# A change to a kernel

A Trainium2 kernel in raw Bass. Each change is traced through the code before it is run; then its result is given, and at the end why.

## The inputs

From the reference program:

~~~python
D_MODEL = 1024
BATCH = 1
SEQ = 256
DEPTH = 2
N_HEADS = 16
HEAD_DIM = D_MODEL // N_HEADS
N_KV_GROUPS = 4
HEADS_PER_GROUP = N_HEADS // N_KV_GROUPS
N_BRANCH = 3
CMP_LEN = 32
CMP_STRIDE = 16
CMP_HIDDEN = 4 * HEAD_DIM
SLC_LEN = 64
SLC_TOP_N = 16
WINDOW = 512
Q_BLOCK = 64
D_FF = 2816
CONV_WIDTH = 3
RMS_EPS = 1e-6
NEG_INF = -1e30
FORCE_SCORE = 1e30
GRID_W = 64
CTX_LEN = 256
N_MIXERS = 3
Q_BLOCK_2 = 128
ROPE_BASE = 10000.0
NORM_EPS = 1e-6
DIFF_DH = 64
DIFF_HEADS = D_MODEL // (2 * DIFF_DH)
GQA_DH = 128
GQA_HEADS = D_MODEL // GQA_DH
GQA_KV_HEADS = max(GQA_HEADS // 4, 1)
GQA_GROUP = GQA_HEADS // GQA_KV_HEADS
GLA_HEADS = 4
GLA_DK = D_MODEL // 2
GLA_DV = D_MODEL
GLA_DK_H = GLA_DK // GLA_HEADS
GLA_DV_H = GLA_DV // GLA_HEADS
GLA_GATE_RANK = 16
GLA_TAU = 16.0
GLA_CHUNK = 64
FFN_HIDDEN = ((8 * D_MODEL // 3 + 255) // 256) * 256
N_A = len(range(0, DEPTH, N_MIXERS))
N_B = len(range(1, DEPTH, N_MIXERS))
N_C = len(range(2, DEPTH, N_MIXERS))
def setup_inputs(seed=0):
    out = dict(first_inputs(seed))
    for name, value in second_inputs(seed + 1).items():
        if name != "x":
            out[name + "_2"] = value
    return out
def setup_inputs(seed=0):
    import zlib
    import numpy as np
    out = dict(_drawn_inputs(seed))
    spreads = {}
    factors = {'ada_b': 2.814,
     'kv_norm_g': 3.07,
     'kv_ada_b': 8.0,
     'cmp_pos': 3.199,
     'ada_b_2': 5.0,
     'norm1_g_2': 8.0,
     'norm2_g_2': 8.0,
     'diff_q_norm_2': 8.0,
     'diff_k_norm_2': 8.0,
     'diff_lambda_q1_2': 64.0,
     'diff_lambda_k1_2': 64.0,
     'diff_lambda_q2_2': 8.0,
     'diff_lambda_k2_2': 8.0,
     'diff_subln_2': 8.0,
     'gqa_q_norm_2': 8.0,
     'gqa_k_norm_2': 8.0}
    for name, (base, spread) in spreads.items():
        noise = np.random.default_rng([zlib.crc32(name.encode()), seed]).standard_normal(out[name].shape)
        drawn = base * np.exp(spread * noise) if base else spread * noise
        out[name] = jnp.asarray(drawn.astype(out[name].dtype))
    for name, factor in factors.items():
        out[name] = (out[name] * factor).astype(out[name].dtype)
    return out
~~~

## The kernel

This version passes the check below. Parts that the changes do not touch are left out, as marked.

~~~python
from contextlib import ExitStack, contextmanager
import concourse.bass as bass
import numpy as np
from concourse import mybir
F32 = mybir.dt.float32
F32R = mybir.dt.float32r
ALU = mybir.AluOpType
ACT = mybir.ActivationFunctionType
AX_X = mybir.AxisListType.X
P = 128
D = 1024
KC = D // P
SEQ = 256
FF = 2816
FC = FF // P
UNIT = 2048
WCOL = UNIT // KC
RING = 3
ADA_RING = 2
EPS = 1e-6
DH = 64
HEADS = 16
GROUPS = 4
R = HEADS // GROUPS
CMP_LEN, CMP_STRIDE = 32, 16
N_CMP = (SEQ - CMP_LEN) // CMP_STRIDE + 1
NB = GROUPS * N_CMP
MASKED = -1e30
GELU_SCALE = (2.0 / np.pi) ** 0.5
GRID_W = 64
LAMBDA_INIT = 0.2
AHEAD = 2
VEC_UNITS = 4
class Tally:
    def __init__(self, marks=None):
        self.known = marks
        self.marks = {}
        self.now = {}
    def done(self, ins, sem, label=None, by=1):
        ins.then_inc(sem, by)
        self.now[sem.name] = self.now.get(sem.name, 0) + by
        if label is not None:
            assert label not in self.marks, label
            self.marks[label] = self.now[sem.name]
    def at(self, label):
        return 1 if self.known is None else self.known[label]
def trace(nc, t, io, out, stop):
    ctx = ExitStack()
    with ctx:
        def sb(name, shape, dt=F32):
            return ctx.enter_context(nc.sbuf_tensor(name, shape, dt))
        def sem(name):
            return ctx.enter_context(nc.semaphore(name))
# ... lines 54 to 63 left out
        diag = sb("diag", [P, 2, 512])
        ident = sb("ident", [P, P])
        ones = sb("ones", [P, P])
        cols = sb("cols", [P, 512])
        modv = sb("modv", [P, 32, 16])
# ... lines 69 to 76 left out
        bank_all = ctx.enter_context(nc.psum_tensor("bank", [P, 8, 512], F32))
        bank = [bank_all[:, i, :] for i in range(8)]
# ... lines 79 to 97 left out
        pe_s = sem("pe_s")
        dve_s = sem("dve_s")
# ... lines 100 to 107 left out
        for name in ("ada_b", "kv_ada_b", "ada_b_2", "norm_g", "kv_norm_g", "norm1_g_2", "norm2_g_2",
# ... lines 109 to 112 left out
            if name == "cmp_pos":
                flat = flat.rearrange("a (r l) d -> (a r) (l d)", l=P // DH)
            elif r == 1:
                flat = flat.rearrange("(r q) -> r q", q=P)
            elif r == 2:
                flat = flat.rearrange("a (r q) -> (a r) q", q=P)
            elif r == 3:
                flat = flat.rearrange("a b (r q) -> (a b r) q", q=P)
            else:
# ... lines 122 to 126 left out
        def rv(v):
            return v if v < 17 else v + 1
        def bias_col(v):
            if v < 9:
                return col_at["ada_b"] + v * KC
            if v < 11:
                return col_at["kv_ada_b"] + (v - 9) * KC
            if v < 20:
                return col_at["ada_b"] + (v - 2) * KC
            return col_at["ada_b_2"] + (v - 20) * KC
        def ada_src(v):
            if v < 9:
                return io["ada_w"][0], v
            if v < 11:
                return io["kv_ada_w"], v - 9
            if v < 20:
                return io["ada_w"][1], v - 11
            return io["ada_w_2"][(v - 20) // 6], (v - 20) % 6
        def norm_col(layer, sub, which):
            return col_at["norm_g"] + ((layer * 3 + sub) * 2 + which) * KC
        plan = [("prologue",)]
        N = dict(unit=0, vec=3, chunk=0, bstep=0, silu=0, step=[0, 0, 0])
        def add(kind, w_in, w_out, T, nvec, v0, g_pre, g_post, weight, steps, parts, bsteps, Td=None):
            hb, slots = (2048, 0) if len(subs) in (4, 5, 6) else (0, 0 if (Td or T) == 512 else 2048)
            s = dict(n=len(subs), kind=kind, Td=Td or T, hb=hb, slots=slots, A=1 if len(subs) == 4 else 0, xb=0 if T == 256 and len(subs) not in (3, 4) else 4, cs=(1, 0) if kind == "diff" else (0, 1),
                     ks=[3, 4, 5, 6, 7, 0, 1, 2] if kind == "diff" else list(range(KC)), w_in=w_in, w_out=w_out, T=T, v=N["vec"], nvec=nvec, v0=v0, u=N["unit"], c=N["chunk"],
                     b=N["bstep"], sc=N["silu"], sb=list(N["step"]), g_pre=g_pre, g_post=g_post, weight=weight,
# ... lines 154 to 177 left out
        def x_mark(si, tt):
            prev = si - 1
            while prev >= 0 and (not subs[prev]["bsteps"] or tt >= subs[prev]["Td"] // P):
                prev -= 1
            return None if prev < 0 else (f"s{prev}", "x", tt, 1)
        n_units = subs[-1]["u"] + subs[-1]["units"] + subs[-1]["bsteps"]
        def for_steps(eng, s, f):
            f(0, None)
            with eng.Fori(1, 3) as i:
                f(0, i)
        def for_b(eng, s, f):
            if s["bsteps"] == FC // 2:
                for j in range(RING):
                    f(j, None)
                with eng.Fori(1, 3) as i:
                    for j in range(RING):
                        f(j, i)
                for j in range(3 * RING, s["bsteps"]):
                    f(j, None)
            else:
                for j in range(s["bsteps"]):
                    f(j, None)
        def y_bank(T, tt, h):
            return bank[(4 + 2 * tt + h) % 8]
        def unit_part(s, tag, n, q):
            return (w_used, s["u"] + n + 1) if q else (pe_s, t.at((tag, "pu", n)))
# ... lines 204 to 226 left out
            def tiles(w, n):
                return 2 if not w.diff and n < 4 else 4
            def out_bank(w, n, half):
                return bank[6 if not w.diff and n == 0 else 2 * (n % 2) + half]
            def nat(w, n):
                return mid[:, 8192 + n % 2 * D:8192 + n % 2 * D + w.tiles(n) * WCOL]
            def dest(w, n, c):
                return w.qT[:, 2 * n + c, :] if n < 4 else w.kT[:, 2 * (n - 4) + c, :]
            def tables(w, n):
                k = 0 if n < 4 else 1
                return (flat_gate[:, k * 1024:k * 1024 + 512], flat_gate[:, k * 1024 + 512:k * 1024 + 1024],
                        flat_diag[:, 512 + k * 256:768 + k * 256])
# ... lines 239 to 245 left out
        NEG_LAM = stat[:, 30:31]
        SUBLN = stat[:, 27:28]
        def gate_bank(s, h):
            return bank[h if s["kind"] in ("nsa", "gqa") else 6 + h]
        def wait_y(eng, s, tag, tt, h):
            if tt == s["Td"] // P - 1 and h == 1:
                eng.wait_ge(w_used, s["u"] + s["units"] + s["bsteps"])
            else:
                eng.wait_ge(pe_s, t.at((tag, "y", tt, h)))
        def upd(h):
            return mid[:, h * 512:(h + 1) * 512]
        def junk(h):
            return silu_t[:, h, :]
        def xn(tt):
            o = (2 + tt) * D if tt < 2 else (6 + tt) * D
            return mid[:, o:o + D]
        def h32(s, k, tt):
            o = D if tt and not s["A"] else 4 * D
            return mid[:, o + k * P:o + (k + 1) * P]
        def groups(s, tt):
            return ((0, 4), (4, 4)) if tt == 0 and not s["A"] else ((0, 1), (1, 1), (2, 2), (4, 2), (6, 2))
        def group_of(s, k, tt):
            return max(k0 for k0, n in groups(s, tt) if k0 <= k)
        def h32_group(s, k0, n, tt):
            o = D if tt and not s["A"] else 4 * D
            return mid[:, o + k0 * P:o + (k0 + n) * P].rearrange("p (k c) -> p k c", c=P)
        def h_group(buf, s, k0, n, tt):
            a = buf[:, s["hb"] + k0 * s["T"]:s["hb"] + (k0 + n) * s["T"]]
            return a.rearrange("p (k t) -> p k t", t=s["T"])[:, :, tt * P:(tt + 1) * P]
        def h32_pair(k):
            return mid[:, 6 * D + k * 256:6 * D + (k + 1) * 256].rearrange("p (t c) -> p t c", t=2)
        def xt(s, tt, k):
            return bank[(s["xb"] + 2 * tt + k // 4) % 8][:, k % 4 * P:(k % 4 + 1) * P]
        def xt_pair(c, k):
            z = (4 + 4 * c + k // 4) % 8
            return bank_all[:, z:z + 3:2, k % 4 * P:(k % 4 + 1) * P]
        def h_at(buf, s, k, tt, n=1):
            o = s["hb"] + k * s["T"] + tt * P
            return buf[:, o:o + n * P]
        def st(kind, tt, j):
            return norm_s[:, 4 * kind + tt, j:j + 1]
        def lo_mark(s, k, c=None):
            if s["T"] == 256:
                return (f"s{s['n']}", "lo", group_of(s, k, 1), 1)
            return (f"s{s['n']}", "lo", k, 1 if c is None else c)
        def early_half(s):
            return s is not None and s["kind"] == "diff"
        KEEP = FC * 256
        at = [KEEP]
        def keep(*shape):
            n = int(np.prod(shape))
            a = mid[:, at[0]:at[0] + n]
            at[0] += n
            return a
# ... lines 300 to 320 left out
        def _(sp):
            def load_unit(u, src, k, i=None, per=0, n=None):
                s = u % RING
                if u >= RING or i is not None:
                    sp.wait_ge(lo_done, u - RING + 1 + (0 if i is None else i * per))
                dst = stage[:, s, 0:k * (n or UNIT // k)].rearrange("p (k n) -> p k n", k=k)
                sp.dma_start(dst, src).then_inc(w_landed[s], 16)
            def load_vec(v, src, j, half, i=None):
                for q in (2 * half, 2 * half + 1):
                    n = rv(v) * VEC_UNITS + q
                    s = n % ADA_RING
                    if v == 27 and i is None:
                        sp.wait_ge(pe_s, t.at(("ada", "free")))
                    if n >= ADA_RING or i is not None:
                        sp.wait_ge(ada_used, n - ADA_RING + 1 + (0 if i is None else i * VEC_UNITS))
                    c0 = j * D if i is None else i * D + j * D
                    a = src[q * 2 * P:(q + 1) * 2 * P, bass.ds(c0, D)].rearrange("(k p) n -> p k n", p=P)
                    sp.dma_start(ada[:, s, :].rearrange("p (k n) -> p k n", k=2), a).then_inc(ada_landed[s], 16)
            def col_unit(w, c0):
                return w[:, bass.ds(c0, WCOL)].rearrange("(k p) n -> p k n", p=P)
            def row_unit(w, r0):
                return w[bass.ds(r0, 2 * P), :].rearrange("(k p) n -> p k n", p=P)
# ... lines 343 to 359 left out
            def load_cmp(kv):
                for q in range(2):
                    n = 17 * VEC_UNITS + 2 * kv + q
                    sp.wait_ge(ada_used, n - ADA_RING + 1)
                    src = io["cmp_w1"][kv][q * D:(q + 1) * D, :].rearrange("(c p) h -> p c h", p=P)
                    sp.dma_start(ada[:, n % ADA_RING, :].rearrange("p (c h) -> p c h", c=KC), src).then_inc(ada_landed[n % ADA_RING], 16)
            cmp_late = []
            late = []
            def single_vec(v):
                for w in late:
                    load_vec(w, *ada_src(w), 1)
                late.clear()
                if v is not None:
                    load_vec(v, *ada_src(v), 0)
                    late.append(v)
# ... lines 375 to 388 left out
            def b_units(s, u):
                def one_unit(j, i):
                    r0 = j * 2 * P if i is None else i * (RING * 2 * P) + j * 2 * P
                    load_unit(u + j, row_unit(s["w_out"], r0), 2, i, RING)
                    if j == 1 and i is None:
                        single_vec(None)
                for_b(sp, s, one_unit)
            for s in subs:
                u = s["u"]
                if s["kind"] == "ffn":
                    src, j0 = ada_src(s["v"]) if s["nvec"] else (None, 0)
                    def block3(k0, i):
                        for k in range(3):
                            c0 = k * WCOL if i is None else i * (3 * WCOL) + k * WCOL
                            c1 = FF + k * WCOL if i is None else i * (3 * WCOL) + (FF + k * WCOL)
                            load_unit(u + 2 * k, col_unit(s["w_in"], c0), KC, i, 6)
                            load_unit(u + 2 * k + 1, col_unit(s["w_in"], c1), KC, i, 6)
                            if i is None and cmp_late:
                                load_cmp(cmp_late.pop())
                            if k < 2 and s["nvec"]:
                                load_vec(s["v"], src, j0, k, i)
# ... lines 410 to 415 left out
                    b_units(s, u + 22)
                elif s["kind"] == "conv":
                    for k in range(4):
                        for part in (1, 2, 0):
# ... lines 420 to 422 left out
                    b_units(s, u)
                elif s["kind"] in ("kv", "nsa", "diff", "gqa"):
                    if s["kind"] in ("diff", "gqa"):
                        load_tables(s)
# ... lines 427 to 441 left out
        def _(pool):
            g = nc.gpsimd
            g.memset(ones[:, :], 1.0)
            t.done(g.memset(cond[:, :, :, :], 0.0), pool_s, "ones")
            t.done(g.memset(ident[:, :], 0.0), pool_s, "id0")
            pool.wait_ge(pool_s, t.at("id0"))
            t.done(g.affine_select(out=ident[:, :], in_=ident[:, :], compare_op=ALU.not_equal, fill=1.0, base=0,
                                   pattern=[[-1, P]], channel_multiplier=1), pool_s, "ident")
            t.done(g.memset(sel[:, :], 0.0), pool_s, "sel0")
            pool.wait_ge(pool_s, t.at("sel0"))
# ... lines 452 to 476 left out
            def lo(s, k0, n, tt):
                tag = f"s{s['n']}"
                pool.wait_ge(act_s, t.at((tag, "hi", k0, tt)))
                t.done(g.tensor_tensor(h_group(h_lo, s, k0, n, tt), h32_group(s, k0, n, tt),
                                       h_group(h_hi, s, k0, n, tt).bitcast(F32), ALU.subtract), pool_s, (tag, "lo", k0, tt))
            def lo_pair(s, k, c):
                tag = f"s{s['n']}"
                pool.wait_ge(act_s, t.at((tag, "hi", k, c)))
                hi = h_at(h_hi, s, k, 2 * c, 2).bitcast(F32).rearrange("p (t c) -> p t c", t=2)
                dst = h_at(h_lo, s, k, 2 * c, 2).rearrange("p (t c) -> p t c", t=2)
                t.done(g.tensor_tensor(dst, h32_pair(k), hi, ALU.subtract), pool_s, (tag, "lo", k, c))
# ... lines 488 to 497 left out
        def _(act):
            a = nc.scalar
            def split(n, i=None, per=0):
                if i is None and n >= n_units:
                    return
                s = n % RING
                k = 0 if i is None else i * per
                act.wait_ge(w_landed[s], 16 * (n // RING + 1) + (0 if i is None else i * (16 * per // RING)))
                if n >= RING or i is not None:
                    act.wait_ge(w_used, n - RING + 1 + k)
                a.copy(w_hi[:, s, :], stage[:, s, :]).then_inc(hi_done, 1)
            def mid_split(s, j, i=None, first=False):
                T = s["Td"]
# ... lines 511 to 515 left out
                if s["T"] == 512 and j == 0 and i is None:
                    act.wait_ge(w_used, u)
                elif j >= RING or i is not None:
                    act.wait_ge(w_used, u - RING + 1 + k)
                if s["kind"] == "diff" and j == 0:
                    act.wait_ge(act_s, t.at((f"s{s['n']}", "evo", 1)))
                elif s["kind"] == "nsa" and j == 0:
                    act.wait_ge(act_s, t.at((f"s{s['n']}", "evO", 5)))
                elif s["kind"] == "gqa" and j == 0:
                    act.wait_ge(act_s, t.at((f"s{s['n']}", "evO", 1)))
                elif s["kind"] not in ("ffn", "conv"):
                    act.wait_ge(act_s, t.at((f"s{s['n']}", "o")))
                elif i is None:
                    act.wait_ge(mid_done, s["c"] + (2 * j + 2 if j < RING else 2 * s["bsteps"]))
                a.copy(h_hi[:, o + slot * 2 * T:o + (slot + 1) * 2 * T], mid[:, bass.ds(c, 2 * T)]).then_inc(mhi_done, 1)
            def y_stats(s, tt):
                tag = f"s{s['n']}"
                if not s["post"]:
                    return
                for h in range(2):
                    wait_y(act, s, tag, tt, h)
                    t.done(a.activation(junk(h), y_bank(s["Td"], tt, h)[:, :], ACT.Square, accum_out=st(0, tt, h)),
                           act_s, (tag, "ss", tt, h))
                act.wait_ge(dve_s, t.at((tag, "mean0", tt)))
                act.wait_ge(act_s, t.at((tag, "ss", tt, 1)))
                t.done(a.activation(st(0, tt, 3), st(0, tt, 1), ACT.Sqrt, scale=1.0 / D, bias=st(0, tt, 2)), act_s, (tag, "root", tt))
# ... lines 542 to 559 left out
            def hi(s, k0, n, tt):
                tag = f"s{s['n']}"
                act.wait_ge(dve_s, t.at((tag, "h32", k0 + n - 1, tt)))
                t.done(a.copy(h_group(h_hi, s, k0, n, tt), h32_group(s, k0, n, tt)), act_s, (tag, "hi", k0, tt))
            def hi_pair(s, k, c):
                tag = f"s{s['n']}"
                act.wait_ge(dve_s, t.at((tag, "h32", k, c)))
                dst = h_at(h_hi, s, k, 2 * c, 2).rearrange("p (t c) -> p t c", t=2)
                t.done(a.copy(dst, h32_pair(k)), act_s, (tag, "hi", k, c))
            def first_half(prev, s):
                for tt in (2, 3):
                    x_norm(prev, s, tt)
                for k in s["ks"][0:5]:
                    hi_pair(s, k, 1)
# ... lines 574 to 608 left out
            def table(func):
                n = len(tables_used)
                tables_used.append(func)
                if n:
                    act.wait_ge(act_s, t.at(("table", n - 1)))
                else:
                    act.wait_ge(pool_s, t.at("ident"))
                t.done(a.activation(stat[:, 26:27], ident[:, 0:1], func), act_s, ("table", n))
            def gate(s, tag, c):
                for h in range(2):
                    act.wait_ge(pe_s, t.at((tag, "gate", c, h)))
                    t.done(a.copy(gate_b[:, c, h * 512:(h + 1) * 512], gate_bank(s, h)[:, :]), act_s, (tag, "gateb", c, h))
            def kv_act(s, tag):
                u = s["u"]
                for n in range(6):
# ... lines 624 to 627 left out
                    if n in (2, 4):
                        for q in range(2):
# ... lines 630 to 634 left out
                            t.done(ins, act_s, (tag, "ev", n, q))
                    elif n in (3, 5):
                        act.wait_ge(w_used, u + n + 1)
                        t.done(a.copy(vn[:, n // 2 - 1, :, :], bank[2 * (n % 2)][:, :].rearrange("p (k c) -> p k c", k=2)), act_s, (tag, "ev", n, 0))
# ... lines 639 to 783 left out
            act.wait_ge(dve_s, t.at("cols"))
            act.wait_ge(pool_s, t.at("ones"))
            for b, name in enumerate(("c", "c_2")):
                a.activation(cond[:, b, :, 0], cols[:, col_at[name]:col_at[name] + KC], ACT.Silu)
# ... lines 788 to 792 left out
            for si, s in enumerate(subs):
# ... lines 794 to 799 left out
                T = s["T"]
                if s["kind"] == "ffn":
# ... lines 802 to 818 left out
                    step(10)
                elif s["kind"] == "conv":
                    for j in range(4):
                        for q in range(3):
                            split(u + 3 * j + q + 2)
                    mid_split(s, 0)
                elif s["kind"] == "kv":
                    kv_act(s, tag)
                    continue
                elif s["kind"] == "nsa":
                    nsa_act(s, tag)
                elif s["kind"] in ("diff", "gqa"):
                    wide_act(s, tag)
                if s["kind"] in ("ffn", "conv"):
# ... lines 833 to 836 left out
                def turn_over(j, i):
                    if i is not None or j + 1 < s["bsteps"]:
                        mid_split(s, j + 1, i)
                    if i is not None or j + AHEAD < s["bsteps"]:
                        split(s["u"] + s["units"] + j + AHEAD, i, RING)
                    if j == 0 and i is None and s["kind"] in ("nsa", "gqa"):
                        gate(s, tag, 0)
                    if j == 1 and i is None and early_half(nxt):
                        first_half(s, nxt)
                nxt = subs[si + 1] if si + 1 < len(subs) else None
                table(ACT.Sqrt)
                for_b(act, s, turn_over)
            boundary(subs[-1], None)
        @block.vector
        def _(dve):
            v = nc.vector
            def split(n, i=None, per=0):
                if i is None and n >= n_units:
                    return
                s = n % RING
                dve.wait_ge(hi_done, n + 1 + (0 if i is None else i * per))
                v.tensor_tensor(w_lo[:, s, :], stage[:, s, :], w_hi[:, s, :].bitcast(F32), ALU.subtract).then_inc(lo_done, 1)
            def mid_split(s, j, i=None):
                T = s["Td"]
                o = s["slots"]
                slot = j % RING
                c = 2 * j * T if i is None else i * (2 * RING * T) + 2 * j * T
                r = slice(o + slot * 2 * T, o + (slot + 1) * 2 * T)
                dve.wait_ge(mhi_done, s["b"] + j + 1 + (0 if i is None else i * RING))
                v.tensor_tensor(h_lo[:, r], mid[:, bass.ds(c, 2 * T)], h_hi[:, r].bitcast(F32), ALU.subtract).then_inc(mlo_done, 1)
            def vec_row(vi, i=None):
                dve.wait_ge(ada_used, (rv(vi) + 1) * VEC_UNITS + (0 if i is None else i * VEC_UNITS))
                v.tensor_copy(ada_row[:, :], bank[4][:, :]).then_inc(ada_rowed, 1)
            def vec_col(vi, i=None):
                dve.wait_ge(ada_sum, rv(vi) + 1 + (0 if i is None else i))
                src = bank[5][:, 0:16].rearrange("p (c s h) -> p s h c", c=4, s=2)
                for st in range(2):
                    if i is None:
                        dst, b = modv[:, vi, 8 * st:8 * st + 8], cols[:, bias_col(vi):bias_col(vi) + 8]
                    else:
                        flat = modv[:, :, :].rearrange("p v c -> p (v c)")
                        dst = flat[:, bass.ds(i * 16 + (vi * 16 + 8 * st), 8)]
                        b = cols[:, bass.ds(i * 8 + bias_col(vi), 8)]
                    ins = v.tensor_tensor(dst.rearrange("p (h c) -> p h c", h=2), src[:, st], b.rearrange("p (h c) -> p h c", h=2), ALU.add)
                ins.then_inc(ada_col, 1)
            def mod_in(s, tag):
                dve.wait_ge(ada_col, rv(s["v0"] + 1) + 1)
                for st in range(s["T"] // 256):
                    g = cols[:, s["g_pre"]:s["g_pre"] + 8]
                    t.done(v.scalar_tensor_tensor(out=modc[:, s["A"], 8 * st:8 * st + 8], in0=modv[:, s["v0"] + 1, 8 * st:8 * st + 8],
                                                  scalar=1.0, in1=g, op0=ALU.add, op1=ALU.mult), dve_s, (tag, "A", st))
            def mean(kind, tt, src, mark):
                dve.wait_ge(act_s, t.at(src))
                t.done(v.tensor_scalar(st(kind, tt, 2), st(kind, tt, 0), 1.0 / D, EPS, ALU.mult, ALU.add), dve_s, mark)
            def inverse(kind, tt, src, mark):
                dve.wait_ge(act_s, t.at(src))
                t.done(v.reciprocal(st(kind, tt, 4), st(kind, tt, 3)), dve_s, mark)
                dve.wait_ge(dve_s, t.at(mark))
# ... lines 895 to 918 left out
            def x_norm(s, tt, meanwhile=()):
                tag = f"s{s['n']}"
                for f in meanwhile[0:1]:
                    f()
                mean(1, tt, (tag, "xss", tt, 0), (tag, "xmean0", tt))
                for f in meanwhile[1:]:
                    f()
                inverse(1, tt, (tag, "xroot", tt), (tag, "rstd", tt))
                t.done(v.tensor_scalar(xn(tt)[:, 0:512], xs[:, tt, 0:512], st(1, tt, 4), None, ALU.mult), dve_s, (tag, "xn", tt))
            def affine(s, k, tt, src_tag):
                tag = f"s{s['n']}"
                dve.wait_ge(pe_s, t.at((src_tag, "tr", tt, k // 4)))
                if s["A"]:
                    if tt:
                        dve.wait_ge(pool_s, t.at((tag, "lo", group_of(s, k, 0), 0)))
                    else:
                        dve.wait_ge(pool_s, t.at((src_tag, "lo", group_of(subs[s["n"] - 1], k, 0), 0)))
                        dve.wait_ge(pool_s, t.at((src_tag, "lo", group_of(subs[s["n"] - 1], k, 1), 1)))
                t.done(v.tensor_scalar(h32(s, k, tt), xt(s, tt, k), modc[:, s["A"], k:k + 1], modv[:, s["v0"], k:k + 1], ALU.mult, ALU.add),
                       dve_s, (tag, "h32", k, tt))
            def affine_pair(s, k, c):
                tag = f"s{s['n']}"
                for tt in (2 * c, 2 * c + 1):
                    dve.wait_ge(pe_s, t.at((tag, "tr", tt, k // 4)))
                if c == s["cs"][1]:
                    dve.wait_ge(pool_s, t.at((tag, "lo", k, s["cs"][0])))
                t.done(v.tensor_scalar(h32_pair(k), xt_pair(c, k), modc[:, s["A"], 8 * c + k:8 * c + k + 1],
                                       modv[:, s["v0"], 8 * c + k:8 * c + k + 1], ALU.mult, ALU.add), dve_s, (tag, "h32", k, c))
            def first_half(s):
                mod_in(s, f"s{s['n']}")
                for tt in (2, 3):
                    x_norm(s, tt)
                for k in s["ks"]:
                    affine_pair(s, k, 1)
            def boundary(prev, s):
# ... lines 954 to 969 left out
                for tt in range(n_prev):
                    y_update(prev, tt)
                    if s["T"] == 256:
                        x_norm(s, tt, one[0:4] if tt == 1 else ())
                    elif n_prev == 2:
                        x_norm(s, tt)
                    else:
# ... lines 977 to 981 left out
            def gate(s, tag, st):
# ... lines 983 to 990 left out
                for h in range(2):
                    if st:
                        dve.wait_ge(pe_s, t.at((tag, "gate", st - 1, h)))
                    for k in range(4):
                        ins = v.tensor_scalar(diag[:, h, k * P:(k + 1) * P], ident[:, :], gv[:, 4 * h + k:4 * h + k + 1], None, ALU.mult)
                    t.done(ins, dve_s, (tag, "diag", st, h))
            def kv_dve(s, tag):
# ... lines 998 to 1150 left out
                def osum(h):
                    dve.wait_ge(act_s, t.at((tag, "osq", h)))
                    t.done(v.reduce_sum(ada_row[:, 4 * h:4 * h + 4], silu_t[:, h % 2, :].rearrange("p (t d) -> p t d", t=4), AX_X), dve_s, (tag, "osum", h))
# ... lines 1154 to 1212 left out
            for si, s in enumerate(subs):
# ... lines 1214 to 1222 left out
                    def step(j, i=None):
                        split(u + 2 * j + 2, i, 6)
                        split(u + 2 * j + 3, i, 6)
                        for q in range(2):
                            k = 0 if i is None else i * 6
                            dve.wait_ge(silu_done, s["sc"] + 2 * j + q + 1 + k)
                            if q == 0:
                                dve.wait_ge(part_done[1], s["sb"][1] + j + 1 + (0 if i is None else i * 3))
                            else:
                                dve.wait_ge(w_used, u + 2 * j + 2 + k)
                            o = (2 * j + q) * T if i is None else i * (6 * T) + (2 * j + q) * T
                            v.tensor_tensor(mid[:, bass.ds(o, T)], silu_t[:, q, 0:T], bank[2 + q][:, 0:T], ALU.mult).then_inc(mid_done, 1)
                    def block3(j0, i):
                        for j in range(3):
                            step(j, i)
                            if j == 1 and s["nvec"]:
                                vec_row(s["v"], i)
                        if s["nvec"]:
                            vec_col(s["v"], i)
# ... lines 1242 to 1253 left out
                elif s["kind"] == "conv":
                    w0 = col_at["a_conv"]
                    for j in range(4):
# ... lines 1257 to 1261 left out
                        for q in range(2):
# ... lines 1263 to 1266 left out
                            L = lambda x: (tag, x, k)
# ... lines 1268 to 1292 left out
                    mid_split(s, 0)
                elif s["kind"] == "kv":
                    kv_dve(s, tag)
                    continue
                elif s["kind"] == "nsa":
                    nsa_dve(s, tag)
                elif s["kind"] in ("diff", "gqa"):
                    wide_dve(s, tag)
                if s["kind"] not in ("ffn", "conv") or T == 512:
                    mid_split(s, 0)
                def turn_over(j, i):
                    if i is not None or j + 1 < s["bsteps"]:
                        mid_split(s, j + 1, i)
                    if i is not None or j + AHEAD < s["bsteps"]:
                        split(s["u"] + s["units"] + j + AHEAD, i, RING)
                    if j == 0 and i is None and s["kind"] in ("nsa", "gqa"):
                        gate(s, tag, 0)
                    if j == 1 and i is None and early_half(nxt):
                        first_half(nxt)
                nxt = subs[si + 1] if si + 1 < len(subs) else None
                for_b(dve, s, turn_over)
            boundary(subs[-1], None)
        @block.tensor
        def _(pe):
            m = nc.tensor
            def vec_acc(vi, half, i=None):
                b = 0 if vi < 20 else 1
                for q in (2 * half, 2 * half + 1):
                    n = rv(vi) * VEC_UNITS + q
                    s = n % ADA_RING
                    pe.wait_ge(ada_landed[s], 16 * (n // ADA_RING + 1) + (0 if i is None else i * (16 * VEC_UNITS // ADA_RING)))
                    for k in range(2):
                        for h in range(2):
                            z = 32 * (2 * k + h)
                            ins = m.matmul(bank[4][z:z + 32, :], cond[:, b, 2 * q + k, :],
                                           ada[:, s, k * D + h * 512:k * D + (h + 1) * 512],
                                           start=(q == 0), stop=(q == VEC_UNITS - 1), tile_position=(0, z))
                    ins.then_inc(ada_used, 1)
            def vec_sum(vi, i=None):
                k = 0 if i is None else i
                if vi or i is not None:
                    pe.wait_ge(ada_col, rv(vi) + k)
                pe.wait_ge(ada_rowed, rv(vi) + 1 + k)
                for c in range(4):
                    ins = m.matmul(bank[5][:, 4 * c:4 * c + 4], ada_row[:, c * P:(c + 1) * P], sel[:, :], start=True, stop=True)
                ins.then_inc(ada_sum, 1)
            def cols_product(s, dst, slot, q, first=False):
# ... lines 1340 to 1352 left out
            def turn(s, tt):
                tag = f"s{s['n']}"
                for h in range(2):
                    pe.wait_ge(*((act_s, t.at((tag, "xnb", tt))) if h else (dve_s, t.at((tag, "xn", tt)))))
                    for k in range(4 * h, 4 * h + 4):
                        ins = m.transpose(xt(s, tt, k), xn(tt)[:, k * P:(k + 1) * P], ident[:, :])
                    t.done(ins, pe_s, (tag, "tr", tt, h))
            def gate(s, tag, c):
                for h in range(2):
                    if c:
                        pe.wait_ge(act_s, t.at((tag, "gateb", c - 1, h)))
                    pe.wait_ge(dve_s, t.at((tag, "diag", c, h)))
                    t.done(m.matmul(gate_bank(s, h)[:, :], ones[:, :], diag[:, h, :], start=True, stop=True), pe_s, (tag, "gate", c, h))
            def down(s, tag, vec, after, after_s):
                T = s["Td"]
# ... lines 1368 to 1377 left out
                def ready(j, i=None):
                    k = 0 if i is None else i * RING
                    pe.wait_ge(lo_done, u + j + 1 + k)
                    pe.wait_ge(mlo_done, s["b"] + j + 1 + k)
# ... lines 1382 to 1397 left out
                def step(j, i):
                    ready(j, i)
                    for tt in range(n_tiles):
                        if s["kind"] == "diff" and j == 0 and tt == 1:
                            pe.wait_ge(act_s, t.at((tag, "gateb", 1, 1)))
                        ins = products(j, i, tt)
                    ins.then_inc(w_used, 1)
# ... lines 1405 to 1448 left out
            def kv_pe(s, tag):
# ... lines 1450 to 1467 left out
                for q in range(VEC_UNITS):
# ... lines 1469 to 1479 left out
                    ins.then_inc(ada_used, 1)
                m.matmul(bank[6][0:64, 0:64], ones[:, 0:64], ones[:, 0:64], start=True, stop=True).then_inc(ada_sum, 1)
                pe.wait_ge(ada_col, 18)
                for half in range(2):
# ... lines 1484 to 1492 left out
            def nsa_pe(s, tag):
# ... lines 1494 to 1512 left out
                for J in range(len(jobs) + 3):
                    if J < len(jobs):
# ... lines 1515 to 1517 left out
                        for r in range(R):
                            half, c = 64 * (r % 2), 2 * g + r // 2
                            keys = kcT[half:half + 64, g * N_CMP:(g + 1) * N_CMP] if br == 0 else kT[half:half + 64, br - 1, g, 0:nk]
                            ins = m.matmul(bank[2 * (J % 2) + r % 2][:, r // 2 * 256:r // 2 * 256 + nk],
                                           qT[half:half + 64, c, tt * P:(tt + 1) * P], keys, start=True, stop=True)
                        t.done(ins, pe_s, (tag, "s", J))
                    if 0 <= J - 2 < len(jobs):
# ... lines 1525 to 1529 left out
                        for kt in range(1 if br == 0 else tt + 1):
                            w = min(P, nk - kt * P)
                            for r in range(R):
                                ins = m.transpose(bank[4 + kt][0:w, r * P:(r + 1) * P], probs[i % 2][:, r, kt * P:kt * P + w], ident[:, :])
                        t.done(ins, pe_s, (tag, "jt", i))
                    if 0 <= J - 3:
                        i = J - 3
                        g, tt, br, nk = jobs[i]
                        ob = bank[6 + (i // 3) % 2][0:64, :]
                        if i >= 6 and i % 3 == 0:
                            pe.wait_ge(act_s, t.at((tag, "evO", i - 4)))
                        pe.wait_ge(act_s, t.at((tag, "evT", i)))
                        if br == 0:
                            ins = m.matmul(ob, vc[0:N_CMP, g * DH:(g + 1) * DH], pT[i % 2][0:N_CMP, 0, :], start=False, stop=True)
                        else:
                            for kt in range(tt + 1):
                                ins = m.matmul(ob, vn[:, br - 1, kt, g * DH:(g + 1) * DH], pT[i % 2][:, kt, :],
                                               start=(br == 1 and kt == 0), stop=False)
                        t.done(ins, pe_s, (tag, "pv", i))
                pe.wait_ge(act_s, t.at((tag, "evO", len(jobs) - 1)))
                pe.wait_ge(act_s, t.at((tag, "evO", len(jobs) - 4)))
            def wide_pe(s, tag):
                w, u = Wide(s), s["u"]
                for n in range(s["units"] + 1):
                    if n < s["units"]:
                        pe.wait_ge(lo_done, u + n + 1)
                        nt = w.tiles(n)
                        order = (2, 3, 0, 1) if w.diff and n == 0 else range(nt)
                        if n == 1 and not w.diff:
                            pe.wait_ge(pool_s, t.at(lo_mark(s, s["ks"][-1], s["cs"][1])))
                        for tt in order:
                            half = tt // 2
                            if n >= 2 and tt % 2 == 0 and half < w.tiles(n - 2) // 2:
                                pe.wait_ge(act_s, t.at((tag, "ev", n - 2, half)))
                            ins = rows_product(s, tag, w.out_bank(n, half)[:, tt % 2 * WCOL:(tt % 2 + 1) * WCOL],
                                               (u + n) % RING, tt, WCOL, n == 0 and tt % 2 == 0)
                            if tt == order[-1]:
                                ins.then_inc(w_used, 1)
                            elif tt % 2:
                                t.done(ins, pe_s, (tag, "pu", n))
                            if w.diff and n == 0 and tt == 2:
                                turn(s, 1)
                    i = n - 1
                    if 0 <= i < w.nk:
                        pe.wait_ge(dve_s, t.at((tag, "rope", i)))
                        if i:
                            pe.wait_ge(act_s, t.at((tag, "evu", i - 1)))
                        for c in range(2):
                            for tt in range(w.tiles(i)):
                                o = tt * WCOL + c * P
                                ins = m.transpose(bank[4 + c][:, tt * P:(tt + 1) * P], w.nat(i)[:, o:o + P], ident[:, :])
                        t.done(ins, pe_s, (tag, "ut", i))
                n = s["units"] - 1
                for k in (n - 1, n):
                    pe.wait_ge(act_s, t.at((tag, "ev", k, 1)))
                pe.wait_ge(act_s, t.at((tag, "evu", w.nk - 1)))
                jobs = diff_jobs if w.diff else gqa_jobs
                for J in range(len(jobs) + 3):
                    if J < len(jobs):
                        h, tt, k0 = jobs[J]
                        b = J % 2
                        if J >= 2:
                            pe.wait_ge(act_s, t.at((tag, "exp", J - 2)))
                        if w.diff:
                            for m_ in range(2):
                                r = slice(64 * m_, 64 * m_ + 64)
                                ins = m.matmul(bank[2 * b + m_][:, 0:(4 - k0) * P], w.qT[r, h, tt * P:(tt + 1) * P],
                                               w.kT[r, h, k0 * P:512], start=True, stop=True)
                        else:
                            ins = m.matmul(bank[b][:, :], w.qT[:, h, tt * P:(tt + 1) * P], w.kT[:, h // 4, :], start=True, stop=True)
                        t.done(ins, pe_s, (tag, "s", J))
                    if 0 <= J - 2 < len(jobs):
                        i = J - 2
                        h, tt, k0 = jobs[i]
                        src, dst = (probs_d[i % 2][0], bank[4 + i % 2]) if w.diff else (probs_g[i % 2], bank[2 + i % 2])
                        pe.wait_ge(dve_s, t.at((tag, "p", i)))
                        if i >= 2:
                            pe.wait_ge(act_s, t.at((tag, "evT", i - 2)))
                        for kt in range(4 - k0):
                            ins = m.transpose(dst[:, kt * P:(kt + 1) * P], src[:, kt * P:(kt + 1) * P], ident[:, :])
                        t.done(ins, pe_s, (tag, "jt", i))
                    if 0 <= J - 3:
                        i = J - 3
                        h, tt, k0 = jobs[i]
                        if h >= 2 and tt == 0:
                            pe.wait_ge(act_s, t.at((tag, "evO", h - 2)))
                        pe.wait_ge(act_s, t.at((tag, "evT", i)))
                        for kt in range(4 - k0):
                            fl = dict(start=(kt == 0), stop=(kt == 3 - k0))
                            if w.diff:
                                ins = m.matmul(bank[6 + h % 2][:, tt * P:(tt + 1) * P], aT_d[i % 2][:, kt * P:(kt + 1) * P],
                                               w.v[:, k0 + kt, h * P:(h + 1) * P], **fl)
                            else:
                                ins = m.matmul(bank[4 + h % 2][:, tt * P:(tt + 1) * P], w.v[:, kt, h // 4 * P:(h // 4 + 1) * P],
                                               pT_g[i % 2][:, kt * P:(kt + 1) * P], **fl)
                        t.done(ins, pe_s, (tag, "pv", i))
                if w.diff:
                    pe.wait_ge(act_s, t.at((tag, "evO", 7)))
                    gate(s, tag, 0)
                    for h in range(8):
                        pe.wait_ge(dve_s, t.at((tag, "on", h)))
                        if h >= 4:
                            pe.wait_ge(act_s, t.at((tag, "evo", h - 4)))
                        for tt in range(4):
                            ins = m.transpose(bank[h % 4][:, tt * P:(tt + 1) * P], w.qT[:, h, tt * P:(tt + 1) * P], ident[:, :])
                        t.done(ins, pe_s, (tag, "ot", h))
                    t.marks[("ada", "free")] = t.now["pe_s"]
                    gate(s, tag, 1)
                pe.wait_ge(act_s, t.at((tag, "o")))
            pe.wait_ge(rows_landed, t.at("small_rows"))
            pe.wait_ge(pool_s, t.at("ident"))
            for b in range((ncol + P - 1) // P):
                rows = min(P, ncol - b * P)
                ins = m.transpose(bank[0][:, b * P:b * P + rows], diag[0:rows, 0, b * P:(b + 1) * P], ident[0:rows, 0:rows])
            t.done(ins, pe_s, "cols_t")
            pe.wait_ge(act_s, t.at("cond"))
            pe.wait_ge(pool_s, t.at(("sel", 3, 1)))
            for vi in range(3):
                vec_acc(vi, 0)
                vec_acc(vi, 1)
                vec_sum(vi)
            def fills(s):
                return s is not None and s["n"] > 0 and s["nvec"] > 0 and s["xb"] == 0
            for si, s in enumerate(subs):
                tag = f"s{si}"
                if si == 0:
                    pe.wait_ge(dve_s, t.at("cols"))
                    pe.wait_ge(ada_col, 3)
                    for tt in range(2):
                        turn(s, tt)
                u, c, T = s["u"], s["c"], s["T"]
                def up_step(j, i, parts, banks, first, also=None):
                    k = 0 if i is None else i * 3
                    for part in range(parts):
                        n = u + parts * j + part
                        pe.wait_ge(lo_done, n + 1 + k * parts)
                        for q in range(2):
                            if s["kind"] == "ffn":
                                if part == 0 and (s["sc"] + 2 * j + q >= 2 or i is not None):
                                    pe.wait_ge(silu_done, s["sc"] + 2 * j + q - 1 + 2 * k)
                                if part == 1 and (c + 2 * j + q >= 2 or i is not None):
                                    pe.wait_ge(mid_done, c + 2 * j + q - 1 + 2 * k)
                            elif j:
                                if part < 2:
                                    pe.wait_ge(dve_s, t.at((tag, "v", 2 * (j - 1) + q)))
                                else:
                                    pe.wait_ge(mid_done, c + 2 * (j - 1) + q + 1)
                            ins = cols_product(s, bank[banks[part] + q], n % RING, q, first and part == 0 and q == 0)
                            ins.then_inc(w_used if q else part_done[part], 1)
                            if also:
                                for f in also.get((part, q), ()):
                                    f()
                early = s["kind"] == "ffn" and T == 256
                if s["kind"] == "ffn":
                    def block3(j0, i):
                        for j in range(3):
                            first = i is None and j == 0
                            if j < 2 and s["nvec"] and not first:
                                vec_acc(s["v"], j, i)
                            up_step(j, i, 2, (0, 2), first,
                                    {(0, 0): (lambda: vec_acc(s["v"], 0),)} if first and s["nvec"] and not fills(s) else None)
                        if s["nvec"]:
                            vec_sum(s["v"], i)
                    for_steps(pe, s, block3)
                    v9, v10 = s["v"] + 3, s["v"] + 4
                    also = {}
                    if s["nvec"]:
                        vec_acc(v9, 0)
                    up_step(9, None, 2, (0, 2), False)
                    if s["nvec"]:
                        vec_acc(v9, 1)
                        also[0, 1] = (lambda: vec_sum(v9), lambda: vec_acc(v10, 0))
                    if early:
                        also[1, 0] = (lambda: gate(s, tag, 0),)
                    up_step(10, None, 2, (0, 2), False, also)
                    if s["nvec"] and not early:
                        vec_acc(v10, 1)
                        vec_sum(v10)
                elif s["kind"] == "conv":
                    for j in range(4):
                        if j:
                            up_step(j, None, 3, (0, 2, 6), False, {(0, 1): (lambda: vec_sum(s["v"] + j - 1),),
                                                                   (1, 0): (lambda: vec_acc(s["v"] + j, 0),)})
                        else:
                            up_step(j, None, 3, (0, 2, 6), True)
                        vec_acc(s["v"] + j, 1)
                    vec_sum(s["v"] + 3)
                    pe.wait_ge(mid_done, c + 8)
                elif s["kind"] == "kv":
                    kv_pe(s, tag)
                    continue
                elif s["kind"] == "nsa":
                    nsa_pe(s, tag)
                elif s["kind"] in ("diff", "gqa"):
                    wide_pe(s, tag)
                if s["kind"] in ("ffn", "conv") and not early:
                    for k in range(s["Td"] // 256):
                        gate(s, tag, k)
                nxt = subs[si + 1] if si + 1 < len(subs) else None
                n_tiles = s["Td"] // P
                def after(tt):
                    if nxt and n_tiles == 4 and tt >= 2:
                        turn(nxt, tt - 2)
                down(s, tag, s["v"] + 4 if early and s["nvec"] else None, after, nxt)
                if nxt:
                    turn(nxt, n_tiles - 2)
                    if fills(nxt):
                        vec_acc(nxt["v"], 0)
                    if not early_half(nxt):
                        turn(nxt, n_tiles - 1)
    return t
NAMES = ["x", "c", "ada_w", "ada_b", "norm_g", "ffn_w_in", "ffn_w_out", "a_w_in", "a_conv", "a_w_out", "kv_norm_g",
         "kv_ada_w", "kv_ada_b", "kv_w", "cmp_pos", "cmp_w1", "cmp_w2", "b_w_in", "b_w_out", "c_2", "ctx_2", "c_ctx_2",
         "ada_w_2", "ada_b_2", "norm1_g_2", "norm2_g_2", "ffn_w_gu_2", "ffn_w_down_2", "diff_w_in_2", "diff_w_out_2",
         "diff_q_norm_2", "diff_k_norm_2", "diff_lambda_q1_2", "diff_lambda_k1_2", "diff_lambda_q2_2",
         "diff_lambda_k2_2", "diff_subln_2", "gqa_w_in_2", "gqa_w_out_2", "gqa_q_norm_2", "gqa_k_norm_2"]
STOP = None
def rope(dh):
    token = np.arange(SEQ)
    half = dh // 2
    inv = np.float32(10000.0) ** (-np.arange(0, half, 2, dtype=np.float32) / np.float32(half))
    axes = [pos.astype(np.float32)[:, None] * inv[None, :] for pos in (token // GRID_W, token % GRID_W)]
    ang = np.concatenate([axes[0], axes[0], axes[1], axes[1]], axis=-1)
    return np.stack([np.cos(ang), np.sin(ang)]).astype(np.float32)
def program(nc, shapes, marks):
    io = {n: nc.dram_tensor(f"in_{n}", shapes[n], F32, kind="ExternalInput").ap() for n in NAMES + ["rope64", "rope128"]}
    out = nc.dram_tensor("out_0", (1, SEQ, D), F32, kind="ExternalOutput").ap()
    return trace(nc, Tally(marks), io, out, STOP).marks
def kernel(**inputs):
    import concourse.bacc as bacc
    from concourse.bass_utils import run_bass_kernel_spmd
    arrays = {f"in_{n}": np.ascontiguousarray(inputs[n]) for n in NAMES}
    for dh in (64, 128):
        arrays[f"in_rope{dh}"] = rope(dh)
    shapes = {n[3:]: a.shape for n, a in arrays.items()}
    marks = program(bacc.Bacc("TRN2", target_bir_lowering=False, num_devices=1), shapes, None)
    nc = bacc.Bacc("TRN2", target_bir_lowering=False, num_devices=1)
    program(nc, shapes, marks)
    r = run_bass_kernel_spmd(nc, [arrays], core_ids=[0])
    return r.results[0]["out_0"]
~~~

## The check

Each version is built for the chip and then run in the instruction-level simulator with its race detector on. The run must end, and the outputs must be finite and agree with the reference within bounds. A version can fail by a data race, a semaphore race, a deadlock, NaN or inf, wrong values, a read of memory that it has not written, or a refusal by the build. The simulator fills memory that was never written with NaN and refuses most reads of bytes that still belong to an earlier tile. The race detector takes semaphore waits and drains, with what follows from them, as order. Queue order serves between TensorE's matmuls and transposes, except in the row-tile case below; on another engine it does not order a compute instruction's write after an earlier compute instruction's read, whatever the distance. It also counts as data races, when nothing orders them, two engines on one PSUM bank and 32-partition quadrant, reads included; two matmuls from different row tiles of one tiling mode into one bank and quadrant; and two Pool instructions in which different Q7 cores both read or both write the same 16 partitions, the cores being counted from each operand's start partition. A wait on an engine's compute instruction covers its earlier compute instructions. Most reads of SBUF or PSUM bytes last written under another tensor's name are refused, padding included.

## Change 1, to the kernel above

~~~diff
--- before.py
+++ after.py
@@ -1735,6 +1735,9 @@
                     turn(nxt, n_tiles - 2)
                     if fills(nxt):
                         vec_acc(nxt["v"], 0)
+                    elif nxt["T"] == 256:
+                        for k in range(13):
+                            m.matmul(bank[4 - nxt["xb"]][:, k % 4 * P:(k % 4 + 1) * P], ones[:, :], ident[:, :], start=True, stop=True)
                     if not early_half(nxt):
                         turn(nxt, n_tiles - 1)
     return t
~~~

### Trace

1. The diff has one hunk, in the TensorE block at the end of the `for si, s in enumerate(subs)` body. Between `turn(nxt, n_tiles - 2)` and `turn(nxt, n_tiles - 1)`, a branch `elif nxt["T"] == 256` issues 13 matmuls `ones` x `ident` into `bank[4 - nxt["xb"]]`, columns `k % 4 * P`, all with `start=True, stop=True`. They touch bank 4 (xb = 0) or bank 0 (xb = 4), and they increment no semaphore.

2. Which transitions run it? `xb` is 0 for T = 256 except in subs 3 and 4. The code's kinds and marks suggest ffn, conv, ffn, kv, ffn, nsa, ffn, diff, ffn, gqa, ffn; `add` is partly left out, so each possibility is treated by its bank. `fills` requires `nvec > 0` and `xb == 0`.
 - Into sub 3 (xb = 4): bank 0.
 - Into sub 4: `kv` does `continue`, so the tail never runs.
 - Into a T = 256 sub with xb = 0 and no vectors (nsa, the final ffn): bank 4.
 - Subs with T = 512 are skipped, and the last sub has `nxt` None, inside `if nxt:`.

3. Are the operands legal? `ones` is [128,128] F32, `ident` is [128,128] F32, and the output is 128 fp32 columns. For k = 0, 5 and 12 the columns are 0:128, 128:256 and 0:128, always inside one 2 KiB bank. The types match `gate`, which also multiplies by `ones`. The PE passed `pe.wait_ge(pool_s, t.at("ident"))` early, and the `ones` memset comes earlier on Pool; a wait on a later Pool instruction covers it. Both operands are initialised.

4. Does bank 0, going into sub 3, still have a reader? The preceding ffn (T = 256) puts part 0 into banks 0 and 1, read by the ACT silu. In step 10 the DVE multiplies after `silu_done` and increments `mid_done`. The ACT `mid_split` for j >= RING waits `s["c"] + 2 * s["bsteps"]`, the DVE one waits `mhi_done`, and `ready` makes the PE wait `mlo_done`. With 11 down steps the last `ready` therefore follows every silu read. The early gate uses banks 6 and 7, because `gate_bank` returns `6 + h` for ffn. `y_bank` with Td = 256 gives banks 4 to 7. Bank 0 is idle.

5. Does the write to bank 0 spoil anything sub 3 needs? Its transposes go to banks 4, 5 and then 6, 7 (`xb + 2 * tt + k // 4`). Later kv units write bank 0 from the PE before they are evicted; the kv details are left out. A TensorE rewrite after the dummies is in queue order, since the Trainium skill's PSUM page says matmul writes land in issue order, and all dummies use the full array, so there are no row tiles.

6. Is bank 4 still being read when the dummies start, say entering nsa? It is `y_bank(256, 0, 0)`, read by ACT in `y_stats` and by DVE in `y_update`, which is partly left out. The dummies come after `turn(nxt, 0)`, which waits `(tag, "xn", 0)` on DVE and `(tag, "xnb", 0)` on ACT. The DVE boundary runs `y_update(prev, tt)` before `x_norm(s, tt)`, so the wait on `xn` covers the DVE reads. The row statistics behind `xn` need the updated tile, and the ACT wait covers the ACT reads before it. Tile 1 lives in banks 6 and 7, still being read then, but the dummies do not touch those.

7. Could a vector accumulation be open in bank 4? A `start=True` there would clear its has-written bits (PSUM page). `vec_acc(nxt["v"], 0)` is the one left half done across this point, and it sits in the `if fills` arm, exclusive with the `elif`. The previous ffn's fifth vector goes to `down`; its body is left out, but bank 4 there must become y's tile 0, already consumed by step 6. `vec_row` reads must precede that reuse.

8. Do later users of bank 4 or 0 rely on old contents? In the job loop of nsa, `start=False` appears only on `ob`, banks 6 and 7. `bank[4 + kt]` takes transposes. The transposed x for xb = 0 is in banks 0 to 3, away from bank 4. The final ffn writes y to bank 4 after its own steps; `products` is left out, but the passing schedule starts y after earlier bank-4 data too.

9. Do semaphore counts or Python names shift? No `then_inc` and no `t.done` is added, so every mark keeps its value. The loop variable `k` is rebound in the block; the queued lambdas use `s`, `j`, `v9`, `v10`, not `k`.

10. No fault is found. The added products look like array-warming filler into an unused bank. The riskiest access is the bank-4 write after y tile 0, closed by the `xn` and `xnb` waits in `turn(nxt, 0)`. The forecast is a pass; the left-out `down` and `y_update` bodies are the remaining doubt.

Verdict before the run: it passes the check (chance of passing: 91 in 100).

### Result

The version passed the check. It also gave the right result on a Trainium2 chip.

## Why change 1 passed

A near version failed with a data race:

~~~text
PsumBankConflict: PSUM bank conflict (core 0): DVE READ(bank) and the earlier PE WRITE(bank) both use PSUM bank 4, partitions 0-31, and nothing orders them: the earlier instruction is PE instruction #3731 and engine DVE is only synchronized with PE instructions through #3714.
Prior Instruction I-12348 :  PE Matmult out=[dt.float32@bank_set+2048:[[4096, 128], [1, 128]]] in=[dt.float32@ident_set:[[128, 128], [1, 128]], dt.float32@ones_set:[[128, 128], [1, 128]]] start_tensor_calc=True stop_tensor_calc=True tile_size=(128, 128) tile_position=(0, 0) 
[cut]
~~~

From that version to this one:

~~~diff
--- before.py
+++ after.py
@@ -1736,7 +1736,7 @@
                     if fills(nxt):
                         vec_acc(nxt["v"], 0)
-                    else:
+                    elif nxt["T"] == 256:
                         for k in range(13):
-                            m.matmul(bank[4][:, k % 4 * P:(k % 4 + 1) * P], ones[:, :], ident[:, :], start=True, stop=True)
+                            m.matmul(bank[4 - nxt["xb"]][:, k % 4 * P:(k % 4 + 1) * P], ones[:, :], ident[:, :], start=True, stop=True)
                     if not early_half(nxt):
                         turn(nxt, n_tiles - 1)
~~~

The place most likely to break was a 256-token sub whose `xb` is 4. There `xt` puts the transposed x of tile 0, columns k = 0 to 3, in `bank[(s["xb"] + 2 * tt + k // 4) % 8]`, which is bank 4. The vector engine reads it in `affine` through `xt(s, tt, k)`, waiting on the tensor engine only for the `(src_tag, "tr", tt, k // 4)` mark that `turn` sets before the dummies. A dummy into bank 4 afterwards would carry no mark and overwrite those columns.

`bank[4 - nxt["xb"]]` prevents this: with `xb` 4 the dummies go to bank 0, with `xb` 0 to bank 4, while `xt` then uses banks 0 to 3. `elif nxt["T"] == 256` drops the 512-token subs, whose paired reads `xt_pair` take banks `(4 + 4 * c + k // 4) % 8` and the one two further on, so bank 4 can hold their x too.

The near version wrote `bank[4]` for every `else`. Its message shows a DVE READ of bank 4, partitions 0-31, against PE #3731, a `ones`/`ident` matmul, with DVE synchronized only through #3714. The message does not name the sub. The rule, one PSUM bank and quadrant for two engines only when ordered, is on the skill's PSUM page and in the message.

The trace in hindsight. The forecast was right. Steps 2, 5 and 6 decided it: bank 0 for `xb` 4, x in banks 4 to 7 there, and y's bank 4 released through the `xn` and `xnb` waits. Step 8 adds that x lies in banks 0 to 3 for `xb` 0. Step 2 took the order of the subs from marks, since `add` is partly left out; steps 6, 7 and 8 leaned on the unprinted parts of `y_update`, `down` and `products`. The pass settles those doubts for the simulator's check, and the reported chip run gave the right result. The trace did not spell out why 512-token subs had to be skipped.

To carry over. When filler matmuls without a semaphore are added after a transpose, work out for each following sub which PSUM banks the transposed tile occupies, and check that the filler's bank is outside them and already released by its last reader on another engine.
